# A change to a kernel

A Trainium2 kernel in Tile. Each change is traced through the code before it is run; then its result is given, and at the end why.

## The inputs

From the reference program:

~~~python
D_MODEL = 2048
BATCH = 1
SEQ = 256
DEPTH = 1
MIX_WIDTH = D_MODEL
HEAD_DIM = 128
ATTN_WIDTH = MIX_WIDTH // 2
ATTN_HEADS = ATTN_WIDTH // HEAD_DIM
POOL_WIDTH = MIX_WIDTH - ATTN_WIDTH
POOL_WINDOWS = (2, 4, 8, 16)
POOL_GROUPS = len(POOL_WINDOWS)
POOL_GROUP_WIDTH = POOL_WIDTH // POOL_GROUPS
IN_WIDTH = 3 * ATTN_WIDTH + POOL_WIDTH
MOBA_BLOCK = 256
MOBA_TOPK = 3
Q_CHUNK = 64
REL_BUCKETS = 32
REL_MAX_DIST = 1024
D_FF = 256 * ((8 * D_MODEL // 3 + 255) // 256)
CONV_WIDTH = 3
EPS = 1e-6
NEG = -1e30
kernel_name = 'hybrid_moba_pool_convffn'
_drawn_inputs = setup_inputs
def setup_inputs(seed: int = 0) -> dict:
    key = jax.random.key(seed)
    ks = jax.random.split(key, 16)
    f32 = jnp.float32
    nrm = lambda k, shape, s: jax.random.normal(k, shape, f32) * s
    return {
        'x': nrm(ks[0], (BATCH, SEQ, D_MODEL), 1.0),
        'attn_norm_g': 1.0 + nrm(ks[1], (DEPTH, D_MODEL), 0.02),
        'w_in': nrm(ks[2], (DEPTH, D_MODEL, IN_WIDTH), D_MODEL ** -0.5),
        'q_norm_g': 1.0 + nrm(ks[3], (DEPTH, HEAD_DIM), 0.02),
        'k_norm_g': 1.0 + nrm(ks[4], (DEPTH, HEAD_DIM), 0.02),
        'rel_bias': nrm(ks[5], (ATTN_HEADS, REL_BUCKETS), 0.5),
        'pool_w': nrm(ks[6], (DEPTH, POOL_GROUPS, POOL_GROUP_WIDTH, POOL_GROUP_WIDTH), POOL_GROUP_WIDTH ** -0.5),
        'pool_scale': 1.0 + nrm(ks[7], (DEPTH, POOL_WIDTH), 0.1),
        'w_out': nrm(ks[8], (DEPTH, MIX_WIDTH, D_MODEL), MIX_WIDTH ** -0.5),
        'ffn_norm_g': 1.0 + nrm(ks[9], (DEPTH, D_MODEL), 0.02),
        'w_up': nrm(ks[10], (DEPTH, D_MODEL, 2 * D_FF), D_MODEL ** -0.5),
        'conv_w': nrm(ks[11], (DEPTH, CONV_WIDTH, 2 * D_FF), CONV_WIDTH ** -0.5),
        'conv_b': nrm(ks[12], (DEPTH, 2 * D_FF), 0.01),
        'w_down': nrm(ks[13], (DEPTH, D_FF, D_MODEL), D_FF ** -0.5),
    }
def setup_inputs(seed=0):
    import zlib
    import numpy as np
    out = dict(_drawn_inputs(seed))
    spreads = {}
    factors = {'attn_norm_g': 4.403, 'q_norm_g': 8.0, 'k_norm_g': 8.0, 'ffn_norm_g': 4.177, 'conv_b': 8.0}
    for name, (base, spread) in spreads.items():
        noise = np.random.default_rng([zlib.crc32(name.encode()), seed]).standard_normal(out[name].shape)
        drawn = base * np.exp(spread * noise) if base else spread * noise
        out[name] = __import__('jax').numpy.asarray(drawn.astype(out[name].dtype))
    for name, factor in factors.items():
        out[name] = (out[name] * factor).astype(out[name].dtype)
    return out
~~~

## The kernel

This version passes the check below. Parts that the changes do not touch are left out, as marked.

~~~python
from contextlib import ExitStack
import numpy as np
import concourse.bass as bass
import concourse.tile as tile
from concourse import mybir
from concourse._compat import with_exitstack
F32 = mybir.dt.float32
F32R = mybir.dt.float32r
AF = mybir.ActivationFunctionType
OP = mybir.AluOpType
AX = mybir.AxisListType
P = 128
D = 2048
S = 256
NT = S // P
HD = 128
NH = 8
KT = D // P
DFF = 5632
NF = DFF // P
WINDOWS = (2, 4, 8, 16)
EPS = 1e-6
NEG = -1e30
L = 384
CH = 2048
HALF = CH // 2
AHEAD = 5
FROM = 36
AFTER_DOWN = (97, 145)
RAWS = 4
C_FFN, C_PS, C_QG, C_KG, C_CW, C_CB = 0, 16, 24, 25, 26, 26 + 3 * 2 * NF
NPAR = C_CB + 2 * NF
OK = (0, 4, 12, 8)
WOFF = ((32, 32), (16, 36))
THIRDS = ((0, 8), (8, 16), (16, 22))
SEVEN = 2 * (((1, 2, 3, 4, 5, 6), (1, 2, 3, 4, 5, 6, 7)),) + (((0, 1, 2, 3, 4), (0, 1, 2, 3)),)
EARLY = (37, 38, 40, 42, 44)
PLACES = ((2, 2.5, 3, 3.5, 4, 4.5, 5, 6, 6.5), (0, 0.5, 1, 1.5, 2, 2.5, 3, 4, 4.5, 5, 6, 6.5), (0, 0.5, 1, 1.5, 2, 2.5, 3, 3.5, 4))
def out_order(blocks, pools):
    a, b, *rest = blocks
    return [a[0], a[1], pools[0], b[0], pools[1], b[1], *a[2:], *b[2:]] + [h for c in rest for h in c]
def down_order(size, sevens, nb):
    return [*sevens, *(j for j in range(size) if j not in sevens)] if nb else list(range(size))
def plan():
    rows = [(k, i) for i, k in enumerate(24 * ["tok"] + 25 * ["feat"])]
    makes, t = list(EARLY), 0
    for (g0, g1), sevens, places in zip(THIRDS, SEVEN, PLACES):
        c = rows[-1][1] + 1
        makes += [len(rows) + 4 * int(p) + (5 if p % 1 else 2) for p in places]
        rows += [("feat", c + i) for i in range(4 * (g1 - g0))]
        c = rows[-1][1] + 1
        for nb in range(2):
            for i, j in enumerate(down_order(g1 - g0, sevens[nb], nb)):
                seven = j in sevens[nb]
                if seven:
                    rows.append(("sum", t))
                    t += 1
                rows.append(("rest" if seven else "tok", c + nb * (g1 - g0) + i))
    assert len(makes) == t, (len(makes), t)
    return rows, makes
def bucket(n):
    if n < 16:
        return n
    k = 0
    while n ** 16 >= 16 ** 16 * 64 ** (k + 1):
        k += 1
    return min(16 + k, 31)
@with_exitstack
def layer(ctx: ExitStack, tc: tile.TileContext, xT, wts, mix, par, rel_d, ident_d, icnt_d, out):
    nc = tc.nc
    ctx.enter_context(tc.manual_schedule())
    keep = ctx.enter_context(tc.tile_pool(name="keep", bufs=1))
    wpool = ctx.enter_context(tc.tile_pool(name="wpool", bufs=3))
    mm = ctx.enter_context(tc.tile_pool(name="mm", bufs=2, space=bass.MemoryType.PSUM))
    sm = ctx.enter_context(tc.tile_pool(name="sm", bufs=2, space=bass.MemoryType.PSUM))
    dram = ctx.enter_context(tc.tile_pool(name="dram", bufs=1, space=bass.MemoryType.DRAM))
    ectx = ExitStack()
    early = ectx.enter_context(tc.tile_pool(name="early", bufs=1))
    def acc(name):
        return mm.tile([P, 2, 512], F32, name=name, tag="acc")
    def aux(name):
        return mm.tile([P, 512], F32, name=name, tag="aux", bufs=2)
    def small(name):
        return sm.tile([P, 512], F32, name=name, tag="small")
    pv = keep.tile([P, NPAR], F32, name="pv")
    def col(c):
        return pv[:, c:c + 1]
    raws, wparts = {}, {}
    rows, makes = plan()
    mixed = [dram.tile([P, CH], F32, name=f"mixed{i}", tag=f"mixed{i}") for i in range(len(makes))]
    order = [r for c in range(len(rows)) for r in [c] + [("make", i) for i, m in enumerate(makes) if m == c]][4:]
    def width(c):
        return 1536 if rows[c][0] == "rest" else CH
    late, free, place = {}, [f"raw{i}" for i in range(RAWS)], {}
    def raw_tile(c):
        tag = place[c] = free.pop(0)
        pool = wpool if tag != f"raw{RAWS}" else late["pool"]
        return pool.tile([P, CH], F32, name="raw", tag=tag, bufs=1)
    def load(c, lo=0, n=None, queue=None):
        if c not in raws:
            raws[c] = raw_tile(c)
        if isinstance(c, tuple):
            src, n = mix[c[1]], CH
        else:
            kind, i = rows[c]
            src, n = (mixed if kind == "sum" else wts)[i], n or width(c)
        s = slice(lo, lo + n)
        (queue or nc.sync).dma_start(raws[c][:, s], src[:, s])
    def split_piece(c, lo, n):
        if c not in wparts:
            wparts[c] = high_tile(c), low_tile(c)
        wh, wl = (w[:, lo:lo + n] for w in wparts[c])
        w = raws[c][:, lo:lo + n]
        nc.scalar.activation(wh, w, AF.Copy)
        nc.vector.tensor_tensor(wl, w, wh.bitcast(F32), op=OP.subtract)
    def high_tile(c):
        o = WOFF[rows[c][0] == "feat"][0]
        return wpool.tile([P, CH + 64], F32R, name="wh", tag="wh", bufs=4)[:, o:o + CH]
    def low_tile(c):
        o = WOFF[rows[c][0] == "feat"][1]
        return wpool.tile([P, CH + 64], F32R, name="wl", tag="wl")[:, o:o + CH]
    def split_half(u):
        split_piece(u // 2, (u % 2) * HALF, HALF)
        if u % 2:
            release(u // 2)
    def split(c):
        split_piece(c, 0, CH)
        release(c)
    def high(c):
        wparts[c] = w, = (high_tile(c)[:, :width(c)],)
        nc.scalar.activation(w, raws[c][:, :width(c)], AF.Copy)
    def low(c):
        wh, = wparts[c]
        wl = low_tile(c)[:, :width(c)]
        nc.vector.tensor_tensor(wl, raws[c][:, :width(c)], wh.bitcast(F32), op=OP.subtract)
        wparts[c] = wh, wl
        release(c)
    def make(i):
        r = raws.pop(("make", i))
        t3, t2, t4 = (r[:, k * 512:(k + 1) * 512] for k in (0, 2, 3))
        nc.vector.tensor_tensor(r[:, :1024], r[:, :1024], r[:, 512:1536], op=OP.add)
        nc.vector.tensor_tensor(t2, t3, t2, op=OP.add)
        nc.vector.tensor_tensor(t4, t2, t4, op=OP.add)
        nc.sync.dma_start(mixed[i], r)
        later(2, lambda: refill(("make", i)))
    def half(u):
        c, k = where[u]
        parts = wparts.pop(c) if k else wparts[c]
        return tuple(w[:, k * HALF:(k + 1) * HALF] for w in parts)
    def release(c):
        raws.pop(c)
        refill(c)
    def refill(c):
        free.append(place.pop(c))
        load_next()
    def load_next():
        if order:
            c = order.pop(0)
            if not isinstance(c, tuple) and c < KT // 2:
                load_xT(2 * c, 2 * c + 2)
            load(c)
    def val_half(u, ps):
        ks = (u,) if u < KT - 2 else (KT - 2, KT - 1)
        parts = [half(k) for k in ks] if u < KT - 1 else st.pop("val")
        if u == KT - 2:
            st["val"] = parts
        if u == 0:
            (wh, wl), = parts
            for lo, n in FIRST:
                b, ws = lo // 512, slice(lo, lo + n)
                for a, w in ((0, wh), (1, wh), (0, wl)):
                    for t in range(NT):
                        nc.tensor.matmul(ps[b][:, t, lo % 512:lo % 512 + n], xh[:, 0, a, t * P:(t + 1) * P], w[:, ws],
                                         start=(a == 0 and w is wh and lo % 512 == 0), stop=False,
                                         skip_group_check=True)
            return
        for b in (0, 1) if u < KT - 2 else (u - KT + 2,):
            for k, (wh, wl) in zip(ks, parts):
                for t in range(NT):
                    ws, ts = slice(b * 512, (b + 1) * 512), slice(t * P, (t + 1) * P)
                    for n, (a, w) in enumerate(((0, wh), (0, wl), (1, wh))):
                        nc.tensor.matmul(ps[b][:, t, :], xh[:, k, a, ts], w[:, ws], start=False,
                                         stop=(k == KT - 1 and n == 2), skip_group_check=True)
    def tok_half(u, act, k0, ps, first, last):
        wh, wl = half(u)
        for k in range(2):
            for t in range(NT):
                ws, ts = slice(k * 512, (k + 1) * 512), slice(t * P, (t + 1) * P)
                for n, (a, w) in enumerate(((0, wh), (0, wl), (1, wh))):
                    nc.tensor.matmul(ps[:, t, :], act[:, k0 + k, a, ts], w[:, ws],
                                     start=(first and k == 0 and n == 0),
                                     stop=(last and k == 1 and n == 2))
    def feat_mm(ps, wh, wl, act, ks, first, last):
# ... lines 194 to 203 left out
    def feat_sum(ps, wh, wl, act, ks, first, last):
        for n, (ws, k) in enumerate(ks):
            for i, (w, a) in enumerate(((wh, 0), (wh, 1), (wl, 0))):
                nc.tensor.matmul(ps, w[:, ws], act[:, k, a, :], start=(first and n == 0 and i == 0),
                                 stop=(last and n == len(ks) - 1 and i == 2))
    def feat_half(u, act, k0, ps, first, last, mm=feat_mm):
        wh, wl = half(u)
        for m in range(2):
            mm(ps[m], wh, wl, act,
               [(slice(k * 256 + m * P, k * 256 + (m + 1) * P), k0 + k) for k in range(4)],
               "apart" if first and m == 0 and rows[where[u][0]][1] in AFTER_DOWN else first, last)
    xh = keep.tile([P, KT, 2, S], F32R, name="xh", tag="h")
    xboth = keep.tile([P, KT + 2 * KT * S], F32, name="xboth", tag="c")
    xin = xboth[:, KT:KT + KT * S].rearrange("p (k t) -> p k t", t=S)
    xsq = xboth[:, KT + KT * S:].rearrange("p (a n) -> p a n", a=4)
    ident = keep.tile([P, P], F32, name="ident")
    ones = keep.tile([P, P], F32, name="ones")
    def load_xT(k0, k1, queue=None):
        c = slice(KT + k0 * S if k0 else 0, KT + k1 * S)
        (queue or nc.sync).dma_start(xboth[:, c], xT[:, c])
    def x_split(k0, k1):
        for k in range(k0, k1):
            g = xboth[:, k:k + 1]
            nc.scalar.activation(xh[:, k, 0, :], xin[:, k, :], AF.Copy, scale=g)
            nc.vector.scalar_tensor_tensor(xh[:, k, 1, :], xin[:, k, :], g,
                                           xh[:, k, 0, :].bitcast(F32), op0=OP.mult, op1=OP.subtract)
    nc.vector.memset(ones, 1.0)
    PAD = 16
    rel = early.tile([NH, 32], F32, name="rel")
    rsb = early.tile([NH, L], F32, name="rsb", tag="e", bufs=3)
    icnt = early.tile([P, 4, 16], F32, name="icnt")
    v = early.tile([P, NT, NH * HD], F32, name="v")
    pa = [early.tile([P, 2, PAD + S], F32, name=f"pa{i}") for i in range(3)]
# ... lines 237 to 239 left out
    ps = small("ps_start")
    for _ in range(8):
        nc.tensor.matmul(ps[:, :P], ones, ones, start=True, stop=True)
    def x_first():
        hi, lo = xh[:, 0, 0, :], xh[:, 0, 1, :]
        nc.vector.tensor_scalar(hi, xin[:, 0, :], xboth[:, :1], None, op0=OP.mult)
        nc.vector.scalar_tensor_tensor(lo, xin[:, 0, :], xboth[:, :1], hi.bitcast(F32), op0=OP.mult, op1=OP.subtract)
    FIRST = ((0, 256), (256, 256), (512, 512))
# ... lines 248 to 275 left out
    band = dram.tile([NH, 32, L], F32, name="band")
    def load_consts():
        nc.sync.dma_start(pv, par)
        nc.sync.dma_start(rel, rel_d)
        nc.sync.dma_start(ident, ident_d)
    def load_late():
        nc.sync.dma_start(icnt, icnt_d)
    def bias_rows():
        nc.gpsimd.tensor_copy(rsb[:, S - 16:S], rel[:, 16:])
        ns = [bucket(n) for n in range(S)]
        for b in range(16, ns[-1] + 1):
            n0 = ns.index(b)
            n1 = n0 + ns.count(b)
            nc.gpsimd.tensor_copy(rsb[:, S - n1:S - n0], rel[:, 31 - b:32 - b].to_broadcast([NH, n1 - n0]))
        nc.gpsimd.dma_start(band, rsb[:, None, :].to_broadcast([NH, 32, L]))
    def bias_tile(h0, queue):
        t = early.tile([P, 4, S], F32, name="T", tag="T")
        for q in range(0, P, 32):
            src = bass.AP(tensor=band.tensor, offset=band.offset + h0 * 32 * L + P - 1 - q,
                          ap=[[L - 1, 32], [32 * L, 4], [1, S]])
            queue.dma_start(t[q:q + 32], src)
        return t
    def rsqrt(dst, t, n, pool, tag):
        s, r = tag if isinstance(tag, tuple) else (pool.tile([P, n], F32, name="rs" + i, tag=tag + i)
                                                   for i in ("_s", "_r"))
        nc.scalar.activation(s, t, AF.Ln)
        nc.scalar.activation(r, s, AF.Exp, scale=-0.5)
        nc.vector.tensor_tensor(s, r, r, op=OP.mult)
        nc.vector.scalar_tensor_tensor(s, s, -0.5, t, op0=OP.mult, op1=OP.mult)
        nc.vector.scalar_tensor_tensor(dst, s, 1.5, r, op0=OP.add, op1=OP.mult)
    def mean_sq(dst, ps):
        nc.vector.tensor_scalar(dst, ps, 1.0 / D, EPS, op0=OP.mult, op1=OP.add)
    def row_scale(dst, sq, pool):
        ps = small("ps_row")
        nc.tensor.matmul(ps[:, :S], ones, sq, start=True, stop=True)
        t = pool.tile([P, S], F32, name="trow", tag="trow")
        mean_sq(t, ps[:, :S])
        rsqrt(dst, t, S, pool, "w")
        return t
    st = {}
    qs = keep.tile([P, 1], F32, name="qs")
    e1 = keep.tile([P, NT], F32, name="e1")
    rrow = keep.tile([P, S], F32, name="rrow", tag="rrow")
    def square(a):
        nc.scalar.activation(xsq[:, a, :], xin[:, 4 * a:4 * a + 4, :], AF.Square)
    def add_squares(a, b, n):
        nc.vector.tensor_tensor(xsq[:, a, :n], xsq[:, a, :n], b, op=OP.add)
    def stats1():
        sq = xsq[:, 0, :S]
        t1 = early.tile([P, NT], F32, name="t1")
        trow = row_scale(rrow, sq, early)
        for t in range(NT):
            nc.vector.tensor_tensor_reduce(sq[:, t * P:(t + 1) * P], trow[:, t * P:(t + 1) * P], ident, 1.0, 0.0,
                                           op0=OP.mult, op1=OP.add, accum_out=t1[:, t:t + 1])
        nc.vector.tensor_scalar(e1, t1, EPS, None, op0=OP.mult)
        nc.vector.scalar_tensor_tensor(qs, col(C_QG), HD ** -0.5, col(C_KG), op0=OP.mult, op1=OP.mult)
    def v_evac(ps, b):
        nc.scalar.activation(v[:, :, b * 512:(b + 1) * 512], ps, AF.Copy)
    def raw_heads(ps, name):
        n = early.tile([P, NT * 4, HD], F32, name=name + "n", tag="hn", bufs=3)
        nc.scalar.activation(n, ps.rearrange("p t (h d) -> p (t h) d", d=HD), AF.Copy)
        return n
    def head_norm(n, name):
        sq = early.tile([P, NT * 4, HD], F32, name="sq", tag="sq")
        nc.scalar.activation(sq, n, AF.Square)
        m = early.tile([P, NT * 4], F32, name="m", tag="m")
# ... lines 342 to 345 left out
        r = early.tile([P, NT * 4], F32, name="hr", tag="hr")
# ... lines 347 to 349 left out
    def turn(src, name, n):
        x = early.tile([P, 4, n, 32], F32, name=name + "x", tag="hn" if n == 8 else "ex", bufs=3 if n == 8 else 2)
        nc.vector.transpose(x.rearrange("p j n b -> p n j b"), src.rearrange("p (n j b) -> p n j b", j=4, b=32))
        return x, dram.tile([P, 4 * n * 32], F32, name=name + "d", tag=name + "d")
    def store(xd, queue):
        x, d = xd
        queue.dma_start(d, x.rearrange("p j n b -> p (j n b)"))
    def land(dst, xd, n, queue):
        d = xd[1]
        for j in range(4):
            src = bass.AP(tensor=d.tensor, offset=d.offset + j * n * 32,
                          ap=[[4 * n * 32, 32], [32 * 4 * n * 32, 4], [1, n * 32]])
            queue.dma_start(dst[32 * j:32 * j + 32].rearrange("a i n b -> a i (n b)"), src)
    def head_T(d, name, tag):
        dst = early.tile([P, 4, NT * 4, 32], F32, name=name, tag=tag, bufs=3 if tag == "hn" else 1)
        land(dst, d, NT * 4, nc.gpsimd if tag == "hn" else nc.sync)
        return dst
    def gains(b):
        q = early.tile([P, NT * 4, 4, 32], F32, name="qT", tag="qT")
        nc.scalar.activation(q, st["qT", b].rearrange("p i n b -> p n i b"), AF.Copy, scale=qs)
        st["qT", b] = q.rearrange("p n i b -> p n (i b)")
    hst = {}
    HALVES = ((0, slice(0, P)), (1, slice(P, L)))
    def scores(h, qT, kT, T):
        j = h % 4
        ps = small("ps_s")
# ... lines 376 to 378 left out
        e = early.tile([P, L], F32, name="e", tag="e", bufs=3)
        mx = early.tile([P, 4], F32, name="mx", tag="mx", bufs=3)
# ... lines 381 to 385 left out
        def exps():
            for t, s in HALVES:
                nc.scalar.activation(e[:, s], e[:, s], AF.Exp, bias=mx[:, t:t + 1], accum_out=mx[:, 2 + t:3 + t])
        deferred.append(exps)
    def normalise(h):
        e, mx = hst[h]
        nc.vector.reciprocal(mx[:, 2:4], mx[:, 2:4])
        for t, s in HALVES:
            nc.vector.scalar_tensor_tensor(e[:, s], e[:, s], mx[:, 2 + t:3 + t], rrow[:, :(t + 1) * P],
                                           op0=OP.mult, op1=OP.mult)
    def probs_turn(h):
        hst[h] = turn(hst[h][0], f"e{h}", 3)
    def probs_T(h):
        d = hst[h]
        eT = early.tile([P, 4, 3, 32], F32, name="eT", tag="eT", bufs=3)
        land(eT, d, 3, nc.gpsimd)
        hst[h] = eT
    def head_out(h):
        eT = hst.pop(h)
        ps = aux("ps_av")
# ... lines 406 to 409 left out
        if "cat" not in st:
            st["cat"] = keep.tile([P, KT, 2, S], F32R, name="cat", tag="c")
# ... lines 412 to 414 left out
    def add_halves(dst, ps):
        nc.scalar.activation(dst, ps[:, :, S:], AF.Copy)
        while pending:
            pending.pop(0)()
        nc.vector.tensor_tensor(dst, ps[:, :, :S], dst, op=OP.add)
    def pool_window(ps, g):
        s = early.tile([P, 2, S], F32, name="pst", tag=("sq", "hn")[g % 2], bufs=(1, 3)[g % 2])
        add_halves(s, ps)
        nc.vector.tensor_tensor(pa[0][:, :, PAD:], s, rrow[:, None, :].to_broadcast([P, 2, S]), op=OP.mult)
        st["win", g] = s
    def window_sums(g, d, n):
        for _ in range(n):
            if d == WINDOWS[g]:
                return
            i = d.bit_length()
            cur, nxt = pa[0 if d == 1 else 1 + i % 2], pa[1 + (i + 1) % 2]
            nc.vector.tensor_tensor(nxt[:, :, PAD:], cur[:, :, PAD:], cur[:, :, PAD - d:PAD + S - d], op=OP.add)
            d *= 2
    def window_mean(g):
        s = st["win", g]
        cur = pa[1 + WINDOWS[g].bit_length() % 2]
        w = WINDOWS[g]
        nc.vector.tensor_tensor(cur[:, :, PAD:PAD + w], cur[:, :, PAD:PAD + w],
                                icnt[:, g:g + 1, :w].to_broadcast([P, 2, w]), op=OP.mult)
        nc.vector.scalar_tensor_tensor(s, cur[:, :, PAD:], 1.0 / w, pa[0][:, :, PAD:], op0=OP.mult, op1=OP.subtract)
    def pool_mixed(g):
        s = st.pop(("win", g))
        c = slice(8 + 2 * g, 10 + 2 * g)
        nc.scalar.activation(st["cat"][:, c, 0, :], s, AF.Copy)
        nc.vector.tensor_tensor(st["cat"][:, c, 1, :], s, st["cat"][:, c, 0, :].bitcast(F32), op=OP.subtract)
    def pool_half(u, g0):
        wh, wl = half(u)
        cat = st["cat"]
        for i in range(2):
            g = g0 - i
            ps = [(small if i else aux)("ps_pool")[:, :S] for m in range(2)]
            for m in range(2):
                feat_sum(ps[m], wh, wl, cat,
                         [(slice((2 * i + k) * 256 + m * P, (2 * i + k) * 256 + (m + 1) * P), 8 + 2 * g + k)
                          for k in range(2)], True, True)
            st["pool", i] = ps
        for i in range(2):
            g, ps = g0 - i, st.pop(("pool", i))
            parts = [(8 + 2 * g + m, ps[m], col(C_PS + 2 * g + m)) for m in range(2)]
            for k, src, gc in parts:
                nc.scalar.activation(cat[:, k, 0, :], src, AF.Copy, scale=gc)
            for k, src, gc in parts:
                nc.vector.scalar_tensor_tensor(cat[:, k, 1, :], src, gc, cat[:, k, 0, :].bitcast(F32),
                                               op0=OP.mult, op1=OP.subtract)
    steps, hooks, pre, deferred = [], [], {}, []
    hold, splits, now, agenda, firsts, pending = set(), [], [0], {}, {}, []
    where = []
    def later(n, f):
        agenda.setdefault(now[0] + n, []).append(f)
    def tok_block(post):
        box = {}
        for i in range(8):
            def run(u, i=i):
                if i == 0:
                    box["ps"] = acc("ps_tok")
                tok_half(u, xh, 2 * i, box["ps"], i == 0, i == 7)
                if i == 7:
                    post(box["ps"])
            steps.append([run])
    def feat_block(act, ks, post, final=False):
        box, runs = {}, []
        for i, k0 in enumerate(ks):
            def run(u, i=i, k0=k0):
                if i == 0:
                    box["acc"] = None if final else acc("ps_feat")
                    box["ps"] = [small("ps_feat")[:, :S] if final else box["acc"][:, m, :] for m in range(2)]
                feat_half(u, act(), k0, box["ps"], i == 0, i == len(ks) - 1, feat_sum if final else feat_mm)
                if i == len(ks) - 1:
                    post(box["ps"] if final else box["acc"])
            runs.append([run])
        return runs
    def after(u, f):
        hooks.append((u, f))
    XK = (0, 4, 8, 12)
    box_v = []
    for k in range(KT):
        def run(u):
            if u == 0:
                box_v.extend(acc("ps_val") for _ in range(2))
            val_half(u, box_v)
            if u >= KT - 2:
                nm = "kq"[u - KT + 2]
                st[nm, 0] = raw_heads(box_v[u - KT + 2], nm + "0")
        steps.append([run])
    for nm in "kq":
        tok_block(lambda ps, nm=nm: st.__setitem__((nm, 1), raw_heads(ps, nm + "1")))
    for b in range(2):
        tok_block(lambda ps, b=b: v_evac(ps, b))
    for g in (3, 2, 1, 0):
# ... lines 509 to 514 left out
        else:
            after(e, lambda g=g: (window_sums(g, 1, 1), window_mean(g)))
            after(e + 1, lambda g=g: deferred.append(lambda: pool_mixed(g)))
    for u in range(AHEAD, 8):
        pre[u - AHEAD] = lambda u=u: x_split(u, u + 1)
# ... lines 520 to 530 left out
    after(17, bias_rows)
    after(23, lambda: st.__setitem__(("T", 0), bias_tile(0, nc.gpsimd)))
    for b in range(2):
        for nm, u0, u1 in (("k", (19, 26)[b], (23, 41)[b]), ("q", (22, 36)[b], (26, 39)[b])):
            after(u0, lambda nm=nm, b=b: (st.__setitem__((nm, b), head_norm(st[nm, b], f"{nm}{b}")),
                                          store(st[nm, b], nc.gpsimd)))
            after(u1, lambda nm=nm, b=b: st.__setitem__(
                (nm + "T", b), head_T(st[nm, b], nm + "T", "kT" if nm == "k" else "hn")))
        after((31, 47)[b], lambda b=b: gains(b))
        for j in range(4):
# ... lines 541 to 543 left out
            after(u, lambda h=h, b=b: scores(h, st["qT", b], st["kT", b], st["T", b]))
            after(u + 1, lambda h=h: (normalise(h), probs_turn(h), store(hst[h], nc.gpsimd)))
            after(ul, lambda h=h: probs_T(h))
        if b == 0:
            after(41, lambda: st.__setitem__(("T", 1), bias_tile(4, nc.sync)))
    def open_late():
        ectx.close()
        pool = ctx.enter_context(tc.tile_pool(name="late", bufs=1))
        late["pool"] = pool
        late["prow"] = pool.tile([P, 8], F32, name="prow", tag="prow")
        late["qrow"] = pool.tile([32, 3, 8], F32, name="qrow", tag="qrow")
        late["x2f"] = [block("x2f").rearrange("p (k t) -> p k t", t=S) for _ in range(4)]
        for k0, k1 in ((0, 2), (2, 4), (4, 8), (8, 12), (12, KT)):
            nc.sync.dma_start(x2_tiles(k0, k1), xT[:, KT + k0 * S:KT + k1 * S].rearrange("p (k t) -> p k t", t=S))
        late["sq"] = pool.tile([P, 2, S], F32, name="sq2", tag="y1")
        late["u"] = pool.tile([P, 2, 2 + S], F32, name="u")
        nc.gpsimd.memset(late["u"][:, :, :2], 0.0)
        free.append(f"raw{RAWS}")
        load_next()
    def x2_tiles(k0, k1):
        return late["x2f"][k0 // 4][:, k0 % 4:k0 % 4 + k1 - k0, :]
    def scratch(name):
        return late["pool"].tile([P, 2, S], F32, name=name, tag="fs", bufs=2)
    def block(name, dt=F32):
        return late["pool"].tile([P, 1024], dt, name=name, tag="sums", bufs=6)
    def residual(ps, g):
        x2, s = x2_tiles(2 * g, 2 * g + 2), scratch("fs")
        add_halves(s, ps)
        nc.vector.tensor_tensor(x2, s, x2, op=OP.add)
        if g == 0:
            nc.scalar.activation(late["sq"], x2, AF.Square)
            return
        s = late["pool"].tile([P, 2, S], F32, name="xs", tag="y0")
        nc.scalar.activation(s, x2, AF.Square)
        nc.vector.tensor_tensor(late["sq"], late["sq"], s, op=OP.add)
    def x2_split(g):
        if "h" not in late:
            late["h"] = keep.tile([P, KT, 2, S], F32R, name="x2h", tag="h")
        x2, dst = x2_tiles(2 * g, 2 * g + 2), late["h"]
        for i in range(2):
            nc.scalar.activation(dst[:, 2 * g + i, 0, :], x2[:, i, :], AF.Copy, scale=col(C_FFN + 2 * g + i))
        for i in range(2):
            nc.vector.scalar_tensor_tensor(dst[:, 2 * g + i, 1, :], x2[:, i, :], col(C_FFN + 2 * g + i),
                                           dst[:, 2 * g + i, 0, :].bitcast(F32), op0=OP.mult, op1=OP.subtract)
    def x2_turn(q):
        if q == 0:
            late["x2"] = late["pool"].tile([P, NT, D], F32, name="x2")
        x = block("x2x").rearrange("p (n j b) -> p n j b", n=8, j=4)
        nc.vector.transpose(x.rearrange("p n j b -> p j n b"),
                            x2_tiles(4 * q, 4 * q + 4).rearrange("p j (n b) -> p j n b", b=32))
        d = dram.tile([P, 1024], F32, name="x2d", tag="x2d", bufs=2)
        nc.gpsimd.dma_start(d, x.rearrange("p n j b -> p (n j b)"))
        for i in range(4):
            for t in range(NT):
                dst = late["x2"][32 * i:32 * i + 32, t, q * 512:(q + 1) * 512]
                nc.gpsimd.dma_start(dst.rearrange("c (j f) -> c j f", j=4),
                                    bass.AP(tensor=d.tensor, offset=d.offset + t * 512 + i * 128,
                                            ap=[[1024, 32], [32 * 1024, 4], [1, 128]]))
    def sums2():
        sq, pool = late["sq"], late["pool"]
        x, r, q = sq[:, 1, :], late["prow"], late["qrow"]
        nc.vector.transpose(x, sq[:, 0, :])
# ... lines 606 to 611 left out
        d = dram.tile([32, 8], F32, name="row_d", tag="row_d")
        nc.gpsimd.dma_start(d, q[:, 0, :])
        late["row"] = pool.tile([P, 2, S], F32, name="row", tag="y0")[:, 0, :]
        nc.gpsimd.dma_start(late["row"], bass.AP(tensor=d.tensor, offset=d.offset, ap=[[0, P], [1, S]]))
    def stats2():
        late["rrow"] = keep.tile([P, S], F32, name="rrow2", tag="rrow")
        a, b = scratch("rs0"), scratch("rs1")
        t = a[:, 0, :]
        mean_sq(t.rearrange("p (j a) -> p a j", a=32), late["row"].rearrange("p (a j) -> p a j", j=8))
        rsqrt(late["rrow"], t, S, late["pool"], (a[:, 1, :], b[:, 0, :]))
    o0 = len(steps)
    outs = []
    for g in range(D // 256):
        def post(ps, g=g):
            residual(ps, g)
            if g == D // 256 - 1:
                sq = late["sq"]
                nc.vector.tensor_tensor(sq[:, 0, :], sq[:, 0, :], sq[:, 1, :], op=OP.add)
                sums2()
                x2_split(g)
        outs.append(feat_block(lambda: st["cat"], OK, post))
    pools = [[lambda u, g=g: pool_half(u, g)] for g in (3, 1)]
    steps += out_order(outs, pools)
# ... lines 635 to 637 left out
    def conv_in(ps):
        s = scratch("fs")
        add_halves(s, ps)
        nc.vector.tensor_tensor(late["u"][:, :, 2:], s, late["rrow"][:, None, :].to_broadcast([P, 2, S]), op=OP.mult)
    def conv(f0_, which, apart=None):
        u = late["u"]
        y = late["pool"].tile([P, 2, S], F32, name="y", tag=f"y{which}")
        z = [scratch("z") for _ in range(2)]
        def half_of(m):
            f = f0_ + m
            cw = [col(C_CW + i * 2 * NF + f) for i in range(3)]
            nc.scalar.activation(y[:, m, :], u[:, m, 2:], AF.Identity, scale=cw[2], bias=col(C_CB + f))
            for i in range(2):
                nc.scalar.activation(z[i][:, m, :], u[:, m, 1 - i:1 - i + S], AF.Copy, scale=cw[1 - i])
        half_of(0)
        later(apart, lambda: half_of(1)) if apart else half_of(1)
        return y, z
    def taps(y, z):
        for t in z:
            nc.vector.tensor_tensor(y, y, t, op=OP.add)
        return y
    def gate(ps, g):
        if g == 0:
            stats2()
        conv_in(ps)
        def rest(parts):
            y = late["gate"] = taps(*parts)
            pending.append(lambda: nc.scalar.activation(y, y, AF.Silu))
        def start():
            parts = conv(2 * g, 0)
            later(2, lambda: rest(parts))
        deferred.append(start)
    def value(ps, g, j, seven, end, at_once):
        conv_in(ps)
        def join(y):
            if j == 0:
                late["hid"] = keep.tile([P, KT, 2, S], F32R, name="hid", tag="c")
            hid, ks = late["hid"], slice(2 * j, 2 * j + 2)
            nc.vector.tensor_tensor(y, y, late["gate"], op=OP.mult)
            pending.append(lambda: nc.scalar.activation(hid[:, ks, 0, :], y, AF.Copy))
            if end:
                pending.pop()()
            later(1 if end and at_once else 2, lambda: rest2(y, hid, ks))
        def rest(parts):
            y = taps(*parts)
            if end:
                later(1 if at_once else 2, lambda: join(y))
            else:
                join(y)
        def start():
            if end and at_once:
                later(2, apart)
                return
            parts = conv(NF + 2 * g, 1)
            later(4 if end else 2, lambda: rest(parts))
        def apart():
            parts = conv(NF + 2 * g, 1, 2)
            later(4, lambda: rest(parts))
        deferred.append(start)
        def rest2(y, hid, ks):
            nc.vector.tensor_tensor(hid[:, ks, 1, :], y, hid[:, ks, 0, :].bitcast(F32), op=OP.subtract)
            if seven:
                f = lambda: late.__setitem__(("S", j), left_sums(y, end, at_once))
                later(16, f) if end else f()
    def left_sums(y, alone, at_once):
        s = y.rearrange("p a (b n) -> p (a b) n", n=P)
        parts = block("sums", F32R).rearrange("p (a b n) -> p a b n", a=2, n=P)
        for out_, a, b, op in ((3, 3, 1, OP.subtract), (1, 0, 1, OP.subtract), (0, 3, 0, OP.add), (2, 2, 0, OP.subtract)):
            nc.vector.tensor_tensor(s[:, out_, :], s[:, a, :], s[:, b, :], op=op)
        pending.append(lambda: nc.scalar.activation(parts[:, 0], s, AF.Copy))
        low_part = lambda: nc.vector.tensor_tensor(parts[:, 1], s, parts[:, 0].bitcast(F32), op=OP.subtract)
        if alone:
            pending.pop()()
            later(2, low_part)
        elif at_once:
            later(5, low_part)
        else:
            firsts.setdefault(now[0] + 4, []).append(low_part)
        return parts
    def product(ps, left, right, first, last):
        (ah, al), (wh, wl) = left, right
        for n, (a, w) in enumerate(((ah, wh), (ah, wl), (al, wh))):
            nc.tensor.matmul(ps, a, w, start=(first and n == 0), stop=(last and n == 2), skip_group_check=True)
    def quarters(c):
        return [tuple(w[:, i * 512:(i + 1) * 512] for w in wparts[c]) for i in range(wparts[c][0].shape[1] // 512)]
    def seven_mixed(u, j, run, first):
        c = where[u][0]
        t3, t1, t2, t4 = quarters(c)
        del wparts[c]
        s2, s3, _, s1 = (tuple(late["S", j][:, a, i, :] for a in range(2)) for i in range(4))
        a22 = tuple(late["hid"][:, 2 * j + 1, a, P:] for a in range(2))
        p1, p5, p6, p7 = run["p"]
        product(p6, s2, t2, first, False)
        product(p7, s3, t3, first, False)
        product(run["c"][1][0], a22, t4, (1, 0) in run["left"], False)
        product(p5, s1, t1, first, False)
    def seven_rest(u, j, run, first, last):
        c = where[u][0]
        b11, b22, b21 = quarters(c)
        del wparts[c]
        a11, a12 = (tuple(late["hid"][:, 2 * j + k, a, :P] for a in range(2)) for k in range(2))
        s4 = tuple(late["S", j][:, a, 2, :] for a in range(2))
        c0 = run["c"][0]
        product(run["p"][0], a11, b11, first, last)
        product(c0[0], a12, b21, (0, 0) in run["left"], False)
        product(c0[1], s4, b22, (0, 1) in run["left"], False)
        run["left"] &= {(1, 1)}
        if last:
            a = scratch("sa").rearrange("p a n -> p (a n)")
            nc.scalar.activation(a, run["p"][0], AF.Copy)
            deferred.append(lambda: seven_sums(run, a))
    def seven_sums(run, a):
        x2, c = late["x2"], run["x2"]
        _, p5, p6, p7 = run.pop("p")
        adds = [lambda: nc.vector.tensor_tensor(c(0, 0), a, c(0, 0), op=OP.add),
                lambda: nc.vector.tensor_tensor(c(0, 1), c(0, 1), b, op=OP.subtract),
                lambda: nc.vector.tensor_tensor(c(1, 0), d, c(1, 0), op=OP.add),
                lambda: nc.vector.tensor_tensor(c(1, 1), c(1, 1), d, op=OP.subtract)]
        if run["n"]:
            b = scratch("sb")
        else:
            b = late["pool"].tile([P, 2, S], F32, name="sb", tag="y0")
        b = b.rearrange("p a n -> p (a n)")
        nc.vector.tensor_tensor(b, a, p6, op=OP.subtract)
        if run["n"]:
            adds.pop(0)()
        d = scratch("sd").rearrange("p a n -> p (a n)")
        nc.vector.tensor_tensor(d, b, p7, op=OP.add)
        second = x2[:, :, run["n"] + 512:run["n"] + 1024]
        nc.vector.tensor_tensor(second, second, p5[:, None, :].to_broadcast([P, 2, 512]), op=OP.subtract)
        for i, f in enumerate(adds):
            f() if run["end"] else later((2 if run["n"] else 4) + 2 * min(i, 2), f)
    def eight_products(u, j, run, fresh, last, final):
        hid = late["hid"]
        parts = [half(u), half(u + 1)]
        for t in range(NT):
            for b in range(2):
                cuts, c = [(run["c"][t][b], 0, 512, (t, b) in fresh)], run["c"][t][b]
                if final and t and b:
                    cuts = [(c[:, :256], 0, 256, (t, b) in fresh), (run["spare"][:, :256], 256, 256, True)]
                for ps, lo, m, new in cuts:
                    w = slice(b * 512 + lo, b * 512 + lo + m)
                    for i, (wh, wl) in enumerate(parts):
                        act = tuple(hid[:, 2 * j + i, a, t * P:(t + 1) * P] for a in range(2))
                        product(ps, act, (wh[:, w], wl[:, w]), new and i == 0, last and i == 1)
                    if final and t and not lo:
                        run["done"](t, b * 512, 512)
                    if lo:
                        x2 = late["x2"][:, t, run["n"] + 768:run["n"] + 1024]
                        nc.vector.tensor_tensor(x2, ps, x2, op=OP.add)
                        nc.sync.dma_start(out[:, t, run["n"] + 768:run["n"] + 1024], x2)
            if last and not (final and t):
                run["done"](t, 0, 1024)
            while splits:
                splits.pop()()
    for n, ((g0, g1), sevens) in enumerate(zip(THIRDS, SEVEN)):
        ups = []
        for g in range(g0, g1):
            ups.append(feat_block(lambda: late["h"], XK, lambda ps, g=g: gate(ps, g)))
            ups.append(feat_block(lambda: late["h"], XK,
                                  lambda ps, g=g, j=g - g0, sevens=sevens, end=g == g1 - 1: value(ps, g, j, any(j in s for s in sevens), end, sevens[0][0] == 0 and g >= g1 - 2)))
        u0 = len(steps)
        steps += [h for b in ups for h in b]
        if n == 0:
            for q in range(4):
                after(u0 + 2 + 3 * q, lambda q=q: x2_turn(q))
        for nb in range(2):
            run = {"n": nb * 1024, "end": n == 2 and nb == 1}
            def done(t, lo, m, run=run, n=n, nb=nb):
                x2 = late["x2"][:, t, run["n"] + lo:run["n"] + lo + m]
                c = run["c"][t]
                if m == 1024:
                    parts = [(c[b], x2[:, b * 512:(b + 1) * 512]) for b in range(2)]
                else:
                    parts = [(c[lo // 512], x2)]
                for b, (ps, x) in enumerate(parts):
                    add = lambda ps=ps, x=x: nc.vector.tensor_tensor(x, ps, x, op=OP.add)
                    later(3, add) if not nb and t and b else add()
                if n == 2:
                    k = min(m, 768 - lo) if nb and t else m
                    store = lambda: nc.sync.dma_start(out[:, t, run["n"] + lo:run["n"] + lo + k], x2[:, :k])
                    store() if nb else later(9, store)
            run["done"] = done
            run["x2"] = lambda t, b, run=run: late["x2"][:, t, run["n"] + b * 512:run["n"] + (b + 1) * 512]
            fresh0 = {(t, b) for t in range(NT) for b in range(2)}
            js = down_order(g1 - g0, sevens[nb], nb)
            for j in js:
                def chunk(u, j=j, nb=nb, run=run, sevens=sevens[nb], js=js, fresh0=fresh0, end=n == 2 and nb == 1):
                    if j == js[0]:
                        run["left"] = set(fresh0)
                        pair = [acc("ps_down") for _ in range(2)]
                        ones_ = [[f("ps_down") for f in (aux, small)] for _ in range(2)]
                        twos = [[t[:, b, :] for b in range(2)] for t in pair]
                        if nb:
                            (p6, p7), (p5, p1), (c10, c00), (c01, c11) = twos + ones_
                            run["c"] = [[c00, c01], [c10, c11]]
                        else:
                            run["c"], ((p6, p7), (p5, p1)) = ones_, twos
                        run["p"] = p1, p5, p6, p7
                        run["spare"] = twos[0][0]
                    if j in sevens:
                        seven_mixed(u, j, run, j == sevens[0])
                    else:
                        eight_products(u, j, run, run["left"], j == js[-1], end and j == js[-1])
                        run["left"] = set()
                if j == js[-1]:
                    hold.add(len(steps))
                steps.append([chunk])
                steps.append([lambda u, j=j, run=run, sevens=sevens[nb]: j in sevens and
                              seven_rest(u, j, run, j == sevens[0], j == sevens[-1])])
    for u, f in hooks:
        steps[u].append(f)
    n = len(steps)
    assert n == 2 * wts.shape[0], (n, wts.shape)
    starts = {}
    for c, (kind, i) in enumerate(rows):
        for k in range(1 if kind in ("sum", "rest") else 2):
            where.append((c, k))
        starts[len(where) - k - 1] = c
    assert n == len(where), (n, len(where))
    for u in range(n):
        if u in pre:
            pre[u]()
        if u + AHEAD < 8:
            split_half(u + AHEAD)
        elif u in starts:
            c, now[0] = starts[u] + 2, u
            for f in firsts.pop(u, ()):
# ... lines 866 to 870 left out
            if FROM <= c < len(rows):
                splits.append(lambda c=c: low(c))
                if u not in hold:
                    splits.pop()()
            for i, m in enumerate(makes):
                if m == c:
                    make(i)
# ... lines 878 to 884 left out
def turned(a):
    return a.reshape(-1, 4, 4, 4, 32).transpose(0, 1, 3, 2, 4).reshape(-1, D)
def chunks(w_in, pool_w, w_out, w_up, w_down):
    def tok(w, c0):
        return [w[k:k + 256, c0:c0 + 512].reshape(2, P, 512).transpose(1, 0, 2).reshape(P, HALF)
                for k in range(0, D, 256)]
    mix = []
    def pair(w, k, c0, seven):
        b11, b12, b21, b22 = (w[(k + i) * P:(k + i + 1) * P, c0 + j * 512:c0 + (j + 1) * 512]
                              for i in range(2) for j in range(2))
        if seven:
            mix.append(np.concatenate([b22, b12, b11, b21], axis=1))
            return [np.concatenate([b11, b22], axis=1), np.concatenate([b21, np.zeros_like(b21)], axis=1)]
        return [np.concatenate([b11, b12], axis=1), np.concatenate([b21, b22], axis=1)]
    def feat(w, c0, ks):
        return [w[k * P:(k + 4) * P, c0:c0 + 256].reshape(4, P, 256).transpose(1, 0, 2).reshape(P, HALF) for k in ks]
    XK = (0, 4, 8, 12)
    out = [np.concatenate([w_in[k:k + P, 1024:1536], w_in[k:k + P, :512]], axis=1) for k in range(0, D, P)]
    for c0 in (1536, 512, 2048, 2560):
        out += tok(w_in, c0)
    pw = feat(pool_w[::-1].reshape(4 * 256, 256), 0, (0, 4))
    for g in (3, 2, 1, 0):
        out += feat(w_in, 3072 + 256 * g, XK)
    out += out_order([feat(w_out, 256 * g, OK) for g in range(D // 256)], pw)
    w_down = turned(w_down)
    for (g0, g1), sevens in zip(THIRDS, SEVEN):
        for g in range(g0, g1):
            out += feat(w_up, 256 * g, XK) + feat(w_up, DFF + 256 * g, XK)
        for nb in range(2):
            for j in down_order(g1 - g0, sevens[nb], nb):
                out += pair(w_down, 2 * (g0 + j), 1024 * nb, j in sevens[nb])
    return np.stack([np.concatenate(out[i:i + 2], axis=1) for i in range(0, len(out), 2)]), np.stack(mix)
def kernel(x, attn_norm_g, w_in, q_norm_g, k_norm_g, rel_bias, pool_w, pool_scale,
           w_out, ffn_norm_g, w_up, conv_w, conv_b, w_down):
    import concourse.bacc as bacc
    from concourse.bass_utils import run_bass_kernel_spmd
    x, w_in, pool_w, w_out, w_up, w_down = (np.asarray(a)[0] for a in (x, w_in, pool_w, w_out, w_up, w_down))
    def cols(a):
        a = np.asarray(a)[0]
        return a.reshape(-1, P).T
    par = np.concatenate([cols(ffn_norm_g), cols(pool_scale), cols(q_norm_g),
                          cols(k_norm_g), cols(conv_w), cols(conv_b)], axis=1)
    icnt = np.ones((P, 4, 16), np.float32)
    for g, w in enumerate(WINDOWS):
        icnt[:, g, :w] = np.float32(w) / (np.arange(w) + 1).astype(np.float32)
    wts, mix = chunks(w_in, pool_w, w_out, w_up, w_down)
    arrays = {
        "xT": np.concatenate([cols(attn_norm_g), x.T.reshape(KT, P, S).transpose(1, 0, 2).reshape(P, KT * S)], axis=1),
        "wts": wts,
        "mix": mix,
        "par": par,
        "rel": np.asarray(rel_bias)[:, ::-1],
        "ident": np.eye(P, dtype=np.float32),
        "icnt": icnt,
    }
    arrays = {f"in_{k}": np.ascontiguousarray(a) for k, a in arrays.items()}
    nc = bacc.Bacc("TRN2", target_bir_lowering=False, num_devices=1, dynamic_dma_scratch_size=8192)
    args = [nc.dram_tensor(k, a.shape, mybir.dt.from_np(a.dtype), kind="ExternalInput").ap()
            for k, a in arrays.items()]
    out = nc.dram_tensor("out", (P, NT, D), F32, kind="ExternalOutput").ap()
    with tile.TileContext(nc) as tc:
        layer(tc, *args, out)
    r = run_bass_kernel_spmd(nc, [arrays], core_ids=[0])
    return np.ascontiguousarray(turned(r.results[0]["out"].transpose(1, 0, 2))).reshape(1, S, D)
~~~

## The check

Each version is built for the chip and then run in the instruction-level simulator with its race detector on. The run must end, and the outputs must be finite and agree with the reference within bounds. A version can fail by a data race, a semaphore race, a deadlock, NaN or inf, wrong values, a read of memory that it has not written, or a refusal by the build. The simulator fills memory that was never written with NaN and refuses most reads of bytes that still belong to an earlier tile. Tile gives a tile its slot at its first write; tiles of one tag take their slots in the order in which the code first writes them, while other ready work may be reordered; a deadlock over slots is found when the kernel is built. The race detector takes semaphore waits and drains, with what follows from them, as order. Queue order serves between TensorE's matmuls and transposes, except in the row-tile case below; on another engine it does not order a compute instruction's write after an earlier compute instruction's read, whatever the distance. It also counts as data races, when nothing orders them, two engines on one PSUM bank and 32-partition quadrant, reads included; two matmuls from different row tiles of one tiling mode into one bank and quadrant; and two Pool instructions in which different Q7 cores both read or both write the same 16 partitions, the cores being counted from each operand's start partition. A wait on an engine's compute instruction covers its earlier compute instructions. Most reads of SBUF or PSUM bytes last written under another tensor's name are refused, padding included.

## Change 1, to the kernel above

~~~diff
--- before.py
+++ after.py
@@ -33,14 +33,14 @@
 OK = (0, 4, 12, 8)
 WOFF = ((32, 32), (16, 36))
 THIRDS = ((0, 8), (8, 16), (16, 22))
-SEVEN = 2 * (((1, 2, 3, 4, 5, 6), (1, 2, 3, 4, 5, 6, 7)),) + (((0, 1, 2, 3, 4), (0, 1, 2, 3)),)
-EARLY = (37, 38, 40, 42, 44)
+SEVEN = 2 * (2 * ((1, 2, 3, 4, 5, 6, 7),),) + (((0, 1, 2, 3, 4), (0, 1, 2, 3)),)
+EARLY = (27, 36, 37, 38, 40, 42, 44)
 PLACES = ((2, 2.5, 3, 3.5, 4, 4.5, 5, 6, 6.5), (0, 0.5, 1, 1.5, 2, 2.5, 3, 4, 4.5, 5, 6, 6.5), (0, 0.5, 1, 1.5, 2, 2.5, 3, 3.5, 4))
 def out_order(blocks, pools):
     a, b, *rest = blocks
     return [a[0], a[1], pools[0], b[0], pools[1], b[1], *a[2:], *b[2:]] + [h for c in rest for h in c]
-def down_order(size, sevens, nb):
-    return [*sevens, *(j for j in range(size) if j not in sevens)] if nb else list(range(size))
+def down_order(size, sevens):
+    return [*sevens, *(j for j in range(size) if j not in sevens)]
 def plan():
     rows = [(k, i) for i, k in enumerate(24 * ["tok"] + 25 * ["feat"])]
     makes, t = list(EARLY), 0
@@ -50,7 +50,7 @@
         rows += [("feat", c + i) for i in range(4 * (g1 - g0))]
         c = rows[-1][1] + 1
         for nb in range(2):
-            for i, j in enumerate(down_order(g1 - g0, sevens[nb], nb)):
+            for i, j in enumerate(down_order(g1 - g0, sevens[nb])):
                 seven = j in sevens[nb]
                 if seven:
                     rows.append(("sum", t))
@@ -556,10 +556,12 @@
         for k0, k1 in ((0, 2), (2, 4), (4, 8), (8, 12), (12, KT)):
             nc.sync.dma_start(x2_tiles(k0, k1), xT[:, KT + k0 * S:KT + k1 * S].rearrange("p (k t) -> p k t", t=S))
         late["sq"] = pool.tile([P, 2, S], F32, name="sq2", tag="y1")
-        late["u"] = pool.tile([P, 2, 2 + S], F32, name="u")
-        nc.gpsimd.memset(late["u"][:, :, :2], 0.0)
+        new_u()
         free.append(f"raw{RAWS}")
         load_next()
+    def new_u():
+        late["u"] = late["pool"].tile([P, 2, 2 + S], F32, name="u", tag="u")
+        nc.gpsimd.memset(late["u"][:, :, :2], 0.0)
     def x2_tiles(k0, k1):
         return late["x2f"][k0 // 4][:, k0 % 4:k0 % 4 + k1 - k0, :]
     def scratch(name):
@@ -659,6 +661,8 @@
     def gate(ps, g):
         if g == 0:
             stats2()
+        elif any(g == g0 for g0, _ in THIRDS):
+            new_u()
         conv_in(ps)
         def rest(parts):
             y = late["gate"] = taps(*parts)
@@ -698,14 +702,18 @@
             nc.vector.tensor_tensor(hid[:, ks, 1, :], y, hid[:, ks, 0, :].bitcast(F32), op=OP.subtract)
             if seven:
                 f = lambda: late.__setitem__(("S", j), left_sums(y, end, at_once))
-                later(16, f) if end else f()
+                later(1, f) if end else f()
     def left_sums(y, alone, at_once):
         s = y.rearrange("p a (b n) -> p (a b) n", n=P)
-        parts = block("sums", F32R).rearrange("p (a b n) -> p a b n", a=2, n=P)
+        if alone:
+            pair = [late["pool"].tile([P, n], F32R, name="sums7", tag=tag)[:, :512] for n, tag in ((516, "u"), (512, "y0"))]
+        else:
+            pair = list(block("sums", F32R).rearrange("p (a n) -> p a n", a=2)[:, a, :] for a in range(2))
+        pair = [t.rearrange("p (b n) -> p b n", n=P) for t in pair]
         for out_, a, b, op in ((3, 3, 1, OP.subtract), (1, 0, 1, OP.subtract), (0, 3, 0, OP.add), (2, 2, 0, OP.subtract)):
             nc.vector.tensor_tensor(s[:, out_, :], s[:, a, :], s[:, b, :], op=op)
-        pending.append(lambda: nc.scalar.activation(parts[:, 0], s, AF.Copy))
-        low_part = lambda: nc.vector.tensor_tensor(parts[:, 1], s, parts[:, 0].bitcast(F32), op=OP.subtract)
+        pending.append(lambda: nc.scalar.activation(pair[0], s, AF.Copy))
+        low_part = lambda: nc.vector.tensor_tensor(pair[1], s, pair[0].bitcast(F32), op=OP.subtract)
         if alone:
             pending.pop()()
             later(2, low_part)
@@ -713,7 +721,7 @@
             later(5, low_part)
         else:
             firsts.setdefault(now[0] + 4, []).append(low_part)
-        return parts
+        return pair
     def product(ps, left, right, first, last):
         (ah, al), (wh, wl) = left, right
         for n, (a, w) in enumerate(((ah, wh), (ah, wl), (al, wh))):
@@ -724,7 +732,7 @@
         c = where[u][0]
         t3, t1, t2, t4 = quarters(c)
         del wparts[c]
-        s2, s3, _, s1 = (tuple(late["S", j][:, a, i, :] for a in range(2)) for i in range(4))
+        s2, s3, _, s1 = (tuple(t[:, i, :] for t in late["S", j]) for i in range(4))
         a22 = tuple(late["hid"][:, 2 * j + 1, a, P:] for a in range(2))
         p1, p5, p6, p7 = run["p"]
         product(p6, s2, t2, first, False)
@@ -736,7 +744,7 @@
         b11, b22, b21 = quarters(c)
         del wparts[c]
         a11, a12 = (tuple(late["hid"][:, 2 * j + k, a, :P] for a in range(2)) for k in range(2))
-        s4 = tuple(late["S", j][:, a, 2, :] for a in range(2))
+        s4 = tuple(t[:, 2, :] for t in late["S", j])
         c0 = run["c"][0]
         product(run["p"][0], a11, b11, first, last)
         product(c0[0], a12, b21, (0, 0) in run["left"], False)
@@ -756,7 +764,7 @@
         if run["n"]:
             b = scratch("sb")
         else:
-            b = late["pool"].tile([P, 2, S], F32, name="sb", tag="y0")
+            b = late["pool"].tile([P, 2, S], F32, name="sb", tag="y1")
         b = b.rearrange("p a n -> p (a n)")
         nc.vector.tensor_tensor(b, a, p6, op=OP.subtract)
         if run["n"]:
@@ -795,7 +803,7 @@
         for g in range(g0, g1):
             ups.append(feat_block(lambda: late["h"], XK, lambda ps, g=g: gate(ps, g)))
             ups.append(feat_block(lambda: late["h"], XK,
-                                  lambda ps, g=g, j=g - g0, sevens=sevens, end=g == g1 - 1: value(ps, g, j, any(j in s for s in sevens), end, sevens[0][0] == 0 and g >= g1 - 2)))
+                                  lambda ps, g=g, j=g - g0, sevens=sevens, end=g == g1 - 1: value(ps, g, j, any(j in s for s in sevens), end, g >= g1 - 2)))
         u0 = len(steps)
         steps += [h for b in ups for h in b]
         if n == 0:
@@ -820,7 +828,7 @@
             run["done"] = done
             run["x2"] = lambda t, b, run=run: late["x2"][:, t, run["n"] + b * 512:run["n"] + (b + 1) * 512]
             fresh0 = {(t, b) for t in range(NT) for b in range(2)}
-            js = down_order(g1 - g0, sevens[nb], nb)
+            js = down_order(g1 - g0, sevens[nb])
             for j in js:
                 def chunk(u, j=j, nb=nb, run=run, sevens=sevens[nb], js=js, fresh0=fresh0, end=n == 2 and nb == 1):
                     if j == js[0]:
@@ -911,7 +919,7 @@
         for g in range(g0, g1):
             out += feat(w_up, 256 * g, XK) + feat(w_up, DFF + 256 * g, XK)
         for nb in range(2):
-            for j in down_order(g1 - g0, sevens[nb], nb):
+            for j in down_order(g1 - g0, sevens[nb]):
                 out += pair(w_down, 2 * (g0 + j), 1024 * nb, j in sevens[nb])
     return np.stack([np.concatenate(out[i:i + 2], axis=1) for i in range(0, len(out), 2)]), np.stack(mix)
 def kernel(x, attn_norm_g, w_in, q_norm_g, k_norm_g, rel_bias, pool_w, pool_scale,
~~~

### Trace

1. The diff, hunk by hunk.
- `SEVEN`, `EARLY`: thirds 0 and 1 use seven products for j=1..7 in both column halves; two early makes are added (27, 36).
- `down_order` loses `nb`; `plan`, `js` and `chunks` follow.
- `new_u()`: "u" becomes a rotating tag, renewed at the first gate of thirds 1 and 2.
- `left_sums`: the end tile uses two tiles in tags "u" and "y0"; the others use `block("sums", F32R)`. `later(16, f)` becomes `later(1, f)`, and a list `pair` is returned.
- `seven_mixed`, `seven_rest` index that list.
- `sb` for n=0 moves from "y0" to "y1".
- `value` gets `at_once` for g >= g1-2 in every third.

2. Does `assert len(makes) == t` hold? Sums: 14 + 14 + 9 = 37. Makes: 7 early + 9 + 12 + 9 = 37. It holds. Sum 13 is made by `PLACES[0][6]`=5, at row 49+20+2=71, before the down rows from 81. Third 1 starts at row 111, and its last make is at 111+24+5=140, before row 143. Row indices 97 and 145 for `AFTER_DOWN` count only `wts` rows, so they stand.

3. Is `raws.pop(("make", i))` fed in time at rows 27 and 36? The order there is 26, 27, make0, 28, 29. Four slots hold 27, make0, 28, 29 once 26 is released, so make0 is loaded. At 36 the four are 36, make1, 37, make2; releasing 36 brings in 38, and make3 is next in the order. Each pop finds its key, whatever slot `open_late` adds.

4. Sevens-first for nb=0. With js=[1,...,7,0], `run["left"] = set(fresh0)` is set at j=1. `seven_mixed` starts c[1][0], `seven_rest` starts c[0][0] and c[0][1], and `run["left"] &= {(1, 1)}` leaves c[1][1] for `eight_products` at j=0. Each accumulator starts once. The four p banks start with `first = j == sevens[0]`. `chunks` emits weights in the same order. Closed.

5. End tile timing. Let d0 be the first down step of third 0. The last value block's post falls at d0-1, where `now[0]` is d0-2. `later(2, apart)` gives d0, the second half d0+2, `rest` d0+4, `join` d0+5, `rest2` d0+6, `left_sums` d0+7, `low_part` d0+9. `seven_mixed` for j=7 runs at d0+12, so both parts are emitted before the read. The dispatch lines of the agenda are left out, but a shift of a step or two changes nothing here.

6. Tags "u" and "y0" for that tile. The last reads of the old u are the conv halves at d0 and d0+2, before the first write of `pair[0]` at d0+7. The gate tile in "y0" is last read in `join`, before `low_part` writes `pair[1]`. Sizes: 516 words match 2*(2+256); 512 words match [2, 256]. The next y0 writer is the next third's gate, after nb=1 has read the sums, and `sb` has moved away to "y1". `new_u` re-zeroes columns 0:2, and `conv_in` fills the rest under the new name. Closed.

7. The tiles that are not `alone`. Old: `parts = block("sums", F32R).rearrange(...)`, one call and one tile, whose two halves were `parts[:, 0]` and `parts[:, 1]`. New: `list(block("sums", F32R).rearrange("p (a n) -> p a n", a=2)[:, a, :] for a in range(2))`. How often is `block` called? The call sits in the element expression of the generator, not in its iterable, so Python evaluates it once per a, that is twice. `pair[0]` is half 0 of one new tile and `pair[1]` is half 1 of another. Every byte read is still written: the activation fills `pair[0]`, `low_part` fills `pair[1]`. Values are therefore right, but slots are spent at two per j.

8. Count of the slots. `block` is `tag="sums", bufs=6`. In third 0, x2f takes four and x2x rotates through the rest; all of these end with the x2 splits and turns. Then j=1 takes two slots, j=2 two and j=3 two: six. j=0 is not in sevens, and j=7 goes elsewhere. j=4 needs a seventh and an eighth, before d0.

9. When is a "sums" slot of j=1 released? Its last readers are `seven_mixed`, `seven_rest` for nb=0 at d0 and d0+1, and again for nb=1 at d0+16 and d0+17, since `late["S", j]` serves both halves. So no slot returns until d0+17.

10. Where does j=4 write? Its activation `nc.scalar.activation(pair[0], s, AF.Copy)` is in `pending`, popped in the `add_halves` of the next gate, g=5, about d0-21. It needs a slot whose last readers are TensorE matmuls of d0+17. That activation sits on ScalarE ahead of later `add_halves` copies, which empty the "acc" tiles (two buffers). The Trainium skill's PSUM page states that ScalarE's and VectorE's queues are strict FIFO. TensorE's later up-projection blocks need those "acc" tiles emptied, and they come before the down products; the MATMULs run in program order too.

11. Can other work be reordered to break the cycle? The layer enters `tc.manual_schedule()`. More basically, nb=1's j=1 products accumulate in tiles that follow nb=0's, and nb=0 includes j=4, which itself reads `late["S", 4]`. So j=4's sums need j=1's release in nb=1, and nb=1's reuse of the "acc" slots follows nb=0's p sums, which include j=4. The cycle is in the data and slots, not only in the queue order.

12. Might earlier rotation hide this? Six live tiles from j=1..3 are all still to be read, so no history frees one. In third 2 five j's would need ten slots in the same way, but third 0 comes first.

13. Weighing. Counts, accumulation starts, the end tile's timing and the moved tags close. The double call of `block` in the generator asks for twelve live tiles from six slots, and the seventh waits on reads that depend on it. This holds on every schedule, and a wait cycle over slots shows when the kernel is built. The forecast is a deadlock.

Verdict before the run: it deadlocks (chance of passing: 4 in 100).

### Result

The version deadlocked.

~~~text
DeadlockException: Deadlock detected!
Tile sums_3697 (needed by I-3787, InstActivation from kernel.py::715) is waiting for a slot of tag 'sums' (without tag= or offset=, a tile's tag is its name) of pool 'late' (bufs=6); all of that tag's slots are held by sums_3073, sums_3074, sums_3281, sums_3282, sums_3489, sums_3490.
Tile raw_3796 (needed by I-3797, InstDMACopy from kernel.py::108) is waiting for a slot of tag 'raw3' of pool 'wpool' (bufs=1); all of that tag's slots are held by raw_3598.
If the tiles on a line above must be live at the same time, raise bufs= for their tag or give some of them another tag.
  line 953, in kernel: with tile.TileContext(nc) as tc:
~~~

## Trying a fix

Steps 7 to 10 found this fault. The message's six holders, `sums_3073` to `sums_3490`, are the pairs of j=1 to 3, and `sums_3697` is the seventh request, for j=4's activation at line 715. The `raw_3796` line is likely a consequence.

~~~diff
--- before.py
+++ after.py
@@ -709,5 +709,6 @@
             pair = [late["pool"].tile([P, n], F32R, name="sums7", tag=tag)[:, :512] for n, tag in ((516, "u"), (512, "y0"))]
         else:
-            pair = list(block("sums", F32R).rearrange("p (a n) -> p a n", a=2)[:, a, :] for a in range(2))
+            both = block("sums", F32R).rearrange("p (a n) -> p a n", a=2)
+            pair = [both[:, a, :] for a in range(2)]
         pair = [t.rearrange("p (b n) -> p b n", n=P) for t in pair]
         for out_, a, b, op in ((3, 3, 1, OP.subtract), (1, 0, 1, OP.subtract), (0, 3, 0, OP.add), (2, 2, 0, OP.subtract)):
~~~

One `block` call per j now serves both halves, so j=1 to 6 of thirds 0 and 1 take exactly the six slots, j=7 takes "u" and "y0", and third 2 needs five. No space is added. The remaining risk is what the deadlock hid: the end tile's new tags, its shorter delay and the makes at 27 and 36. Third 2 already ran with sevens first and the `at_once` timing, so a pass is likely. Chance of passing: 86 in 100.

The patched version passed the check.

The patched version passed in the simulator and was not run on a chip. The run confirms that one `block` call per j removes the deadlock, with j=7 in "u" and "y0" and the makes at 27 and 36. Only that call differs between the version that deadlocked and the one that passed. The patch cures the fault and keeps the whole change.

## Why change 1 failed

The rule that decides the case comes from the code and the message: the tiles of a tag that must be live together may not outnumber its `bufs`. A call in a generator's element expression runs once per item, so splitting a tile into halves that way doubles the tiles.

Before the change `block` was called once per j: j=1 to 6 took the six slots, and `later(16, f)` put off j=7 until the second half had read j=1's sums.

On a chip. The build stops while the instructions are being ordered, so no program exists and nothing reaches a chip.

The trace in hindsight. Steps 7 to 9 decided it; the message confirms the doubled tiles and the seventh request, which is made for the activation that step 10 names.

Step 10 is wrong on where j=4's activation is emptied. The `add_halves` of the gate g=5 empties `join`'s activation of `hid`, which `rest2` reads afterwards. The sums' activation is appended only in `rest2`, so the `add_halves` of the value block of g=5 empties it, about d0-17. The wait it describes is the same.

Step 5 rested partly on the left-out agenda dispatch lines, and step 3 on the order of the refills; the patched version passed with `later(1, f)` and with the makes at 27 and 36 unchanged. For `rest2` to follow the activation of `hid`, `start` must run a step after the post, not in it as step 5 takes it; the end tile's steps then likely fall two later, with `low_part` at d0+11, still before d0+12.

To carry over. When a tile allocation is moved into a comprehension or generator, check whether the call sits in the repeated element expression, and count the tiles live at once against the tag's `bufs`.
